# A change to a kernel

A Trainium2 kernel in raw Bass. Each change is traced through the code before it is run; then its result is given, and at the end why.

## The inputs

From the reference program:

~~~python
D_MODEL = 1024
BATCH = 1
SEQ = 512
DEPTH = 4
CHUNK = 64
N_META = 16
N_MIXERS = 3
N_POOL_LAYERS = (DEPTH + 2) // 3
N_DIFF_LAYERS = (DEPTH + 1) // 3
N_CONV_LAYERS = DEPTH // 3
POOL_WINDOWS = (2, 4, 8, 16)
POOL_GROUP = D_MODEL // len(POOL_WINDOWS)
DA_HEADS = 8
DA_HEAD_DIM = D_MODEL // (2 * DA_HEADS)
Q_BLOCK = 128
REL_BUCKETS = 32
REL_MAX_DIST = 128
CONV_WIDTH = 31
FFN_HIDDEN = ((8 * D_MODEL + 3 * 256 - 1) // (3 * 256)) * 256
RMS_EPS = 1e-6
LN_EPS = 1e-5
SUBLN_EPS = 1e-5
kernel_name = 'hybrid_pool_diffattn_conformer_trunk'
_drawn_inputs = setup_inputs
def setup_inputs(seed: int = 0) -> dict:
    key = jax.random.key(seed)
    ks = jax.random.split(key, 32)
    D, F = D_MODEL, FFN_HIDDEN
    return {
        'x': _normal(ks[0], (BATCH, SEQ, D), 1.0),
        'meta_tokens': _normal(ks[1], (N_META, D), 1.0),
        'norm_mix_g': 1.0 + _normal(ks[2], (DEPTH, D), 0.05),
        'norm_ffn_g': 1.0 + _normal(ks[3], (DEPTH, D), 0.05),
        'final_norm_g': 1.0 + _normal(ks[4], (D,), 0.05),
        'rel_bias_table': _normal(ks[5], (REL_BUCKETS, DA_HEADS), 0.5),
        'pool_w': _normal(ks[6], (N_POOL_LAYERS, len(POOL_WINDOWS), POOL_GROUP, POOL_GROUP), POOL_GROUP ** -0.5),
        'pool_b': _normal(ks[7], (N_POOL_LAYERS, D), 0.02),
        'pool_scale': 0.5 + _normal(ks[8], (N_POOL_LAYERS, D), 0.05),
        'attn_w_qkv': _normal(ks[9], (N_DIFF_LAYERS, D, 3 * D), D ** -0.5),
        'attn_w_o': _normal(ks[10], (N_DIFF_LAYERS, D, D), D ** -0.5),
        'attn_lambda_q1': _normal(ks[11], (N_DIFF_LAYERS, DA_HEAD_DIM), 0.1),
        'attn_lambda_k1': _normal(ks[12], (N_DIFF_LAYERS, DA_HEAD_DIM), 0.1),
        'attn_lambda_q2': _normal(ks[13], (N_DIFF_LAYERS, DA_HEAD_DIM), 0.1),
        'attn_lambda_k2': _normal(ks[14], (N_DIFF_LAYERS, DA_HEAD_DIM), 0.1),
        'attn_subln_g': 1.0 + _normal(ks[15], (N_DIFF_LAYERS, 2 * DA_HEAD_DIM), 0.05),
        'conv_w_in': _normal(ks[16], (N_CONV_LAYERS, D, 2 * D), D ** -0.5),
        'conv_b_in': _normal(ks[17], (N_CONV_LAYERS, 2 * D), 0.02),
        'conv_dw_w': _normal(ks[18], (N_CONV_LAYERS, CONV_WIDTH, D), CONV_WIDTH ** -0.5),
        'conv_dw_b': _normal(ks[19], (N_CONV_LAYERS, D), 0.02),
        'conv_ln_g': 1.0 + _normal(ks[20], (N_CONV_LAYERS, D), 0.05),
        'conv_ln_b': _normal(ks[21], (N_CONV_LAYERS, D), 0.02),
        'conv_w_out': _normal(ks[22], (N_CONV_LAYERS, D, D), D ** -0.5),
        'conv_b_out': _normal(ks[23], (N_CONV_LAYERS, D), 0.02),
        'ffn_w_gate': _normal(ks[24], (DEPTH, D, F), D ** -0.5),
        'ffn_w_up': _normal(ks[25], (DEPTH, D, F), D ** -0.5),
        'ffn_w_down': _normal(ks[26], (DEPTH, F, D), F ** -0.5),
    }
def setup_inputs(seed=0):
    import zlib
    import numpy as np
    out = dict(_drawn_inputs(seed))
    spreads = {}
    factors = {'conv_b_in': 6.062, 'conv_dw_b': 3.624, 'conv_ln_b': 6.416, 'conv_b_out': 4.35}
    for name, (base, spread) in spreads.items():
        noise = np.random.default_rng([zlib.crc32(name.encode()), seed]).standard_normal(out[name].shape)
        drawn = base * np.exp(spread * noise) if base else spread * noise
        out[name] = __import__('jax').numpy.asarray(drawn.astype(out[name].dtype))
    for name, factor in factors.items():
        out[name] = (out[name] * factor).astype(out[name].dtype)
    return out
~~~

## The kernel

This version passes the check below. Parts that the changes do not touch are left out, as marked.

~~~python
import math
from contextlib import ExitStack
import numpy as np
import concourse.bass as bass
from concourse import mybir
F32 = mybir.dt.float32
F32R = mybir.dt.float32r
I32 = mybir.dt.int32
ALU = mybir.AluOpType
ACT = mybir.ActivationFunctionType
ds = bass.ds
P = 128
D = 1024
SEQ = 512
META = 16
TOK = META + SEQ
HALF = TOK // 2
NB = D // P
PAIRS = NB // 2
# ... lines 20 to 25 left out
TAPS = 31
TENSOR_TAPS = 13
UPAD = TAPS - 1
WINDOWS = (2, 4, 8, 16)
EDGE = max(WINDOWS)
# ... lines 31 to 38 stand in the diff
FIRST0 = BAND0 + CUT - OVER + WIDE
LOW0 = FIRST0 + CUT
BANDS = LOW0 + EDGE
QT = SEQ // P
RMS_EPS, LN_EPS, SUBLN_EPS = 1e-6, 1e-5, 1e-5
LAM_INIT = 0.8 - 0.6 * math.exp(-0.3 * 1)
SLOT = 1024
# ... lines 46 to 52 left out
SUB = SLOT // 2
# ... lines 54 to 62 left out
(ROW_MIX, ROW_FFN, ROW_POOL_B, ROW_POOL_S, ROW_CONV_IN, ROW_DW, ROW_DWB, ROW_LNG, ROW_LNB,
 ROW_CONV_OUT, ROW_SUBLN) = 0, 4, 8, 10, 12, 14, 45, 46, 47, 48, 49
ROWS = 50
(R_POOL0, R_FFN0, R_ATTN, R_FFN1, R_CONV, R_LN, R_FFN2, R_POOL3, R_FFN3, R_FINAL) = range(10)
# ... lines 67 to 72 stand in the diff
def t5_bucket(rel):
    half, exact = BUCKETS // 2, BUCKETS // 4
# ... lines 75 to 94 left out
    for layer in range(4):
        if layer in (0, 3):
# ... lines 97 to 117 left out
class Memory:
    def __init__(self, nc, ctx):
# ... lines 120 to 122 left out
        ctx.enter_context(nc.sbuf_tensor("arena", [P, words], F32))
# ... lines 124 to 126 left out
        self.y_hi = new("y_hi", [P, NB * TOK], F32R)
# ... lines 128 to 131 left out
        self.ident = new("ident", [P, P])
        self.ones = new("ones", [P, P])
        self.vec = new("vec", [P, NB * ROWS])
# ... lines 135 to 140 stand in the diff
        self.tok_i = new("tok_i", [P, 8], I32)
        self.lam_s = new("lam_s", [P, 8])
        self.neg_lam = self.lam_s[:, 4:5]
        self.sub_gain = self.lam_s[:, 5:6]
# ... lines 145 to 147 left out
        self.z_hi = new("z_hi", [P, TILES, D], F32R)
# ... lines 149 to 151 left out
        self.x_square = new("x_square", [P, NB * TOK])
        self.lam_rows = new("lam_rows", [P, 4, HEAD_DIM])
        self.lam_prod = new("lam_prod", [P, HEAD_DIM])
        self.table = new("table", [HEADS, BUCKETS])
        self.rel = new("rel", [HEADS, REL_PITCH])
        self.vec_rows = new("vec_rows", [ROWS, D])
        self.x_rows = new("x_rows", [P, TILES, D])
# ... lines 159 to 222 left out
        self.cv_square = new("cv_square", [P, NB * TOK])
# ... lines 224 to 233 left out
        new = Placer(nc, y_at, end)
        self.out_rows = new("out_rows", [P, QT, D])
# ... lines 236 to 242 stand in the diff
        self.rel_once_out = sem("rel_once_out")
        self.rel_out = sem("rel_out")
# ... lines 245 to 248 left out
        self.vec_ready = sem("vec_ready")
# ... lines 250 to 255 stand in the diff
        self.lo_ready = sem("lo_ready")
        self.tile_used = sem("tile_used")
        self.h_ready = sem("h_ready")
        self.sumsq_ready = sem("sumsq_ready")
# ... lines 260 to 292 left out
        self.turned = sem("turned")
# ... lines 294 to 303 left out
        self.square_ready = sem("square_ready")
# ... lines 305 to 339 left out
def wait(eng, sem, value):
    if not (isinstance(value, int) and value <= 0):
        eng.wait_ge(sem, value)
# ... lines 343 to 349 stand in the diff
    if isinstance(h, int) and h == 1:
# ... lines 351 to 363 left out
def trunk(nc, a, out):
    cols, first = plan()
    tiles = len(cols)
    ctx = ExitStack()
# ... lines 368 to 373 stand in the diff
        bands_dram = nc.dram_tensor("bands_scratch", [P, 4, BANDS], F32, kind="Internal").ap()
        rel_dram = nc.dram_tensor("rel_scratch", [HEADS, P, REL_PITCH], F32, kind="Internal").ap()
        def vec_col(row, block):
            return m.vec[:, ds(block * ROWS + row, 1)]
        def blk(t, d, t0=0, n=TOK):
            return t[:, ds(d * TOK + t0, n)]
        def halves(ap, half=HALF):
            return ap if half == SEQ else ap.rearrange("p (b n) -> p b n", b=2)
# ... lines 382 to 386 left out
        def raw_of(kind, c0, c1):
            at = 2 * SLOT * (kind == "up")
# ... lines 389 to 403 left out
            return 2 * pair_of(layer, q) + (kind == "up")
# ... lines 405 to 415 stand in the diff
                              (ROW_LNB, "conv_ln_b"), (ROW_CONV_OUT, "conv_b_out")):
                n = a[name].shape[0]
# ... lines 418 to 424 stand in the diff
                sp.dma_start(m.w_raw[:, slot, at_col:at_col + width].rearrange("p (k c) -> p k c", k=src.shape[1]),
                             src).then_inc(raw_in[slot], 16)
            def free(off, i, per):
                if off >= SLOTS:
                    sp.wait_ge(s.lo_ready, off + i * per - SLOTS + 1)
# ... lines 430 to 450 left out
            def load_ffn(layer):
                wg, wu, wd = (a[name][layer] for name in ("ffn_w_gate", "ffn_w_up", "ffn_w_down"))
                part0, down0 = first[f"part{layer}"], first[f"down{layer}"]
                def load_product_pair(i, q):
                    f0 = HEAD_F + 2 * q
                    for slot, (w, f) in enumerate(((wg, f0 + 1), (wg, f0), (wu, f0 + 1), (wu, f0))):
                        if q in (0, 2 * MID_PARTS):
                            sp.wait_ge(s.lo_ready, i * 4 + (part0 + 2 * q + slot + 1))
                        else:
                            sp.wait_ge(s.op_lo, i * 12 + 3 * (2 * pair_of(layer, q) - 1 + slot // 2))
                        load(slot, 0, 4, columns(w, 0, D, i * (4 * P) + f * P), 0, SLOT)
                def load_part(i, j):
                    for c in range(4):
                        if j == 0:
                            free(part0 + c, 0, 4)
                        else:
                            sp.wait_ge(s.op_lo, i * 12 + 3 * (2 * pair_of(layer, 2 * j) - 1 + c // 2))
# ... lines 468 to 477 left out
                for d in range(NB):
                    if d < 4:
                        sp.wait_ge(s.op_lo, 3 * (2 * pair_of(layer, FFN_PAIRS) - 1 + d // 2))
# ... lines 481 to 484 left out
            for n, name in enumerate(("attn_lambda_q1", "attn_lambda_k1", "attn_lambda_q2", "attn_lambda_k2")):
                sp.dma_start(m.lam_rows[:, n, :], a[name].to_broadcast([P, HEAD_DIM])).then_inc(s.lam_in, 16)
            with nc.allow_non_contiguous_dma(reason="256 values, once"):
                sp.dma_start(m.table[:, :], a["rel_bias_table"].rearrange("b h -> h b")).then_inc(s.table_in, 16)
# ... lines 489 to 503 left out
            sp.wait_ge(s.tile_used, tiles)
            sp.dma_start(m.gain_rows[:, :], a["final_norm_g"].rearrange("(o n) -> o n", o=1).to_broadcast([P, D]))\
                .then_inc(s.gain_in, 16)
            for i in range(QT):
                sp.wait_ge(s.out_ready, i + 1)
                sp.dma_start(out[0, i * P:(i + 1) * P, :], m.out_rows[:, i, :]).then_inc(s.out_done, 16)
            sp.wait_ge(s.out_done, 16 * QT)
        @block.gpsimd
        def _(pool):
            pool.memset(m.vec_rows[:, :], 0.0).then_inc(s.vec_zeroed, 1)
# ... lines 514 to 540 left out
            diagonal = m.ident[:, :].rearrange("p (o c) -> p o c", o=1).to_broadcast([P, 4, P])
            for at in (BAND0, FIRST0):
                t = m.bands_raw[:, :, at:at + P]
                e = pool.tensor_tensor(t, t, diagonal, ALU.subtract)
            e.then_inc(s.band_built, 1)
            def sum_squares(r, hn):
                wait(pool, s.token_sums, r)
                wait(pool, s.rstd_sums, spreads(r))
                if r not in SUMS_OF_SQUARES:
# ... lines 550 to 566 stand in the diff
                last = pool.tensor_copy(m.rel[:, i0:i0 + n], m.table[:, b:b + 1].to_broadcast([HEADS, n]))
            pool.drain().then_inc(s.rel_ready, 1)
            sum_squares(R_FFN0, H_POOL0)
            sum_squares(R_ATTN, H_FFN0)
# ... lines 571 to 609 left out
            with pool.Fori(0, NB - 1) as d:
                pool.wait_ge(s.cv_ready, d + 1)
                pool.tensor_tensor(m.cv_sum[:, :], m.cv_sum[:, :], blk(m.cv, d), ALU.add).then_inc(s.cv_summed, 1)
# ... lines 613 to 621 left out
        def _(pe):
# ... lines 623 to 631 left out
            def sum_tokens(r, starts=(0, 128, 256, 384, TOK - P), bank=7):
                pe.wait_ge(s.sumsq_ready, NB * (pool_sums(r) + 1))
# ... lines 634 to 640 left out
            def sum_squares(r, square, between=None):
                nth = SUMS_OF_PAIRS.index(r)
                for j in range(PAIRS):
                    if between and j > 0:
                        between()
                    pe.wait_ge(s.square_pairs, PAIRS * nth + j + 1)
# ... lines 647 to 656 left out
            def pool_layer(name, which, r, yn, hn):
                t0 = first[name]
                def rows_times_weights(i):
# ... lines 660 to 663 left out
                    if i == 4:
                        pe.wait_ge(s.z_ready, TILES * which + 1)
                    for g in range(4):
                        if i == 0:
                            pe.wait_ge(s.lo_ready, t0 + g + 1)
                            pe.wait_ge(s.y_ready, NB * yn + 2 * g + 2)
                        out = ps[0:rows, base + g // 2, (g % 2) * 256:(g % 2 + 1) * 256]
                        for k in range(2):
                            at = (2 * g + k) * TOK + TILE_STARTS[i]
# ... lines 673 to 679 left out
                pe.wait_ge(s.h_ready, NB * hn)
# ... lines 681 to 691 left out
            def windows(d, which, hn):
                g, base = d // 2, 4 + 2 * (d % 2)
                low, high = ps[:, base, CUT:512], ps[:, base + 1, 0:WIDE]
                def z_of(i):
                    if d == 0 and i in (0, TILES - 1):
                        pe.wait_ge(s.z_ready, TILES * which + max(i + 1, TILES - 1))
                    return [t[0:TILE_ROWS[i], i, d * P:(d + 1) * P] for t in (m.z_hi, m.z_lo)]
                if d >= 2:
                    pe.wait_ge(s.h_ready, NB * hn + d - 1)
                hi, lo = z_of(0)
# ... lines 702 to 708 stand in the diff
                        mm = pe.matmul(out[:, c0:c1], z, m.bands[0:TILE_ROWS[i], g, at:at + c1 - c0],
                                       start=i == 2 and n == 0, stop=i in (1, 4) and n == 1)
                mm.then_inc(s.pooled, 1)
            def convolve(c, par):
                pe.wait_ge(s.taps_ready, c + 1)
                pe.wait_ge(s.u_lo_ready, c + 1)
                for tap in range(TENSOR_TAPS):
                    for n, (w, u) in enumerate(((m.tap_hi, m.u_hi), (m.tap_hi, m.u_lo), (m.tap_lo, m.u_hi))):
# ... lines 717 to 721 left out
            def pair_layer(name, n, e0, r, yn, hn, t0, half, conv=False, pooled=None):
                tile0 = first[name]
                def head_by_blocks():
                    if pooled is None:
                        pe.wait_ge(s.h_ready, NB * hn + 4)
# ... lines 727 to 730 left out
                    for k in range(NB):
                        pe.wait_ge(s.y_ready, NB * yn + k + 1)
# ... lines 733 to 740 left out
                def pairs(i, head, pars=range(2)):
                    for par in pars:
# ... lines 743 to 745 left out
                        elif head:
                            pe.wait_ge(s.h_ready, NB * hn + 7 + par)
                        else:
                            pe.wait_ge(s.pairs_read, i * 2 + (e0 + par - 1))
                        for c in range(2):
# ... lines 751 to 758 left out
                            for k in range(NB):
                                if head and par == 0 and c == 0:
                                    pe.wait_ge(s.y_ready, NB * yn + k + 1)
# ... lines 762 to 764 left out
                            if head and par == 0:
                                if c == 0:
                                    pe.wait_ge(s.h_ready, NB * (hn + 1))
# ... lines 768 to 781 left out
            def out_layer(name, hn, x_hi, x_lo, split, per_round, ready, ready0, entry, t0=0, half=HALF):
                tile0 = first[name]
                per = per_round * len(split)
                def round_of(i, head):
                    for g in range(per_round):
# ... lines 787 to 789 left out
                        else:
                            pe.wait_ge(s.h_ready, i * per_round + (NB * hn + g - 1))
# ... lines 792 to 825 left out
            def ffn(layer, r, yn, hn, t0=0, half=HALF, pooled=None):
# ... lines 827 to 832 left out
                def products(i, q, kind):
# ... lines 834 to 837 left out
                    def product(sub, t, bank):
                        for k in range(4):
                            at = sub * SUB + k * P
# ... lines 841 to 899 left out
                def down():
# ... lines 901 to 974 left out
            def weights_times_v(h):
                parts = [(0, META, m.wtm_hi[:, 0:QT, :].rearrange("p j e -> p (j e)"),
                          m.wtm_lo[:, 0:QT, :].rearrange("p j e -> p (j e)"), 0)]
                for i in range(QT):
                    row, cols_i = (i, slice(i * P, QT * P)) if i < QT - 1 else (1, slice(0, P))
# ... lines 980 to 1004 left out
            def attn_out(g, k):
                tile = first["attn_out"] + g
                if k == 0:
                    pe.wait_ge(s.lo_ready, tile + 1)
                    if g == 0:
                        pe.wait_ge(s.qkv_read, 3 * HEADS)
                    elif g == 1:
                        pe.wait_ge(s.scores_read, 5 * HEADS - 1)
                    elif g == 2:
                        pe.wait_ge(s.o_copied, HEADS)
                    elif g == 3:
                        pe.wait_ge(s.o_normed, HEADS)
                    elif g >= 4:
                        pe.wait_ge(s.h_ready, NB * H_ATTN + g - 3)
                pe.wait_ge(s.o_lo_ready, k + 1)
                mm = chunk(2 * (g % 4), HALF, tile % SLOTS, k * P, operand(m.o_hi, k, 0, HALF),
                           operand(m.o_lo, k, 0, HALF), k == 0, k == HEADS - 1)
                if k == HEADS - 1:
                    mm.then_inc(s.tile_used, 1)
            def turn_last_weights(h):
# ... lines 1025 to 1027 left out
                pe.transpose(ps[:, 6, P:2 * P], m.weights_meta[:, :], m.ident[:, :]).then_inc(s.turned, 1)
            def attention_step(h, par, proj, mid, old):
# ... lines 1030 to 1044 left out
                if proj and isinstance(h, int) and h == 0:
                    pe.wait_ge(s.h_ready, NB * (H_FFN0 + 1))
# ... lines 1047 to 1071 left out
                if mid:
                    banks67_free(h, "w01")
                    turn_weights(h1, (0, 1)).then_inc(s.turned, 1)
# ... lines 1075 to 1086 left out
                if mid:
                    banks67_free(h, "w2")
                    turn_weights(h1, (2,)).then_inc(s.turned, 1)
            def attention_end():
# ... lines 1091 to 1096 left out
                pe.wait_ge(s.lo_ready, first["attn_out"] + 3)
# ... lines 1098 to 1101 left out
                for k in range(2, HEADS - 1):
                    attn_out(2, k)
                banks67_free(HEADS + 1, "o")
                spread_factors(h2)
                for g in range(3):
                    attn_out(g, HEADS - 1)
                for g in range(3, NB):
# ... lines 1109 to 1128 stand in the diff
            attention_step(0, 0, True, False, False)
            attention_step(1, 1, True, True, False)
            with pe.Fori(1, HEADS // 2) as i:
# ... lines 1132 to 1135 left out
            ffn(1, R_FFN1, Y_FFN1, H_ATTN)
            pair_layer("conv_in", NB, 2 * HEAD_F, R_CONV, Y_CONV, H_FFN1, 0, HALF, conv=True)
# ... lines 1138 to 1159 left out
            pe.wait_ge(s.h_ready, NB * (H_FFN3 + 1))
            for i in range(QT):
                if i == 3:
                    pe.wait_ge(s.rstd_ready, R_FINAL + 1)
# ... lines 1164 to 1179 left out
        def _(act):
# ... lines 1181 to 1187 left out
                act.activation(m.w_hi[:, slot, 0:n], m.w_raw[:, slot, 0:n], ACT.Copy).then_inc(s.hi_ready, 1)
            def y_hi(d, hn, yn, row, t0, n):
# ... lines 1190 to 1195 stand in the diff
                    act.activation(blk(square, d), blk(src, d), ACT.Square).then_inc(s.square_ready, 1)
            def rounds(name, groups, per_group, n_rounds, epilogue, peel=False, early=0):
                tiles_of = ahead(name, groups, per_group, n_rounds)
                per_round = groups // n_rounds
                def one(i, last, ahead=0):
                    for g in range(per_round):
                        for t, n in tiles_of(last, g):
                            if not (last and g < early):
                                split_hi(t + ahead, i, per_round * per_group, n)
                        epilogue(i * per_round + g)
                if peel:
                    one(0, False, early)
                if int(peel) < n_rounds - 1:
                    with act.Fori(int(peel), n_rounds - 1) as i:
                        one(i, False)
                one(n_rounds - 1, True)
            def pool_layer(name, which, r, y_in, hn, yn, row):
# ... lines 1213 to 1215 left out
                if name == "pool0":
                    act.wait_ge(s.vec_ready, 1)
                    for d in range(NB):
                        y_hi(d, H_IN, Y_POOL0, ROW_MIX + 0, 0, TOK)
                    act.wait_ge(s.band_built, 1)
                    act.activation(m.bands[:, :, 0:LOW0], m.bands_raw[:, :, :], ACT.Copy).then_inc(s.band_hi_ready, 1)
# ... lines 1222 to 1228 stand in the diff
                if name == "pool0":
                    act.wait_ge(s.band_ready, 1)
                    act.dma_start(bands_dram, m.bands[:, :, :].bitcast(F32)).then_inc(s.bands_out, 16)
                act.wait_ge(s.tok_ready, which + 1)
                for i in range(TILES):
                    if i < TILES - 1:
                        act.wait_ge(s.z_done, (TILES - 1) * which + i + 1)
                    else:
                        act.wait_ge(s.tile_used, tile0 + 4)
# ... lines 1238 to 1243 stand in the diff
                    y_hi(d, hn, yn, row, 0, TOK)
                    act.activation(blk(m.x_square, d), blk(m.h, d), ACT.Square).then_inc(s.square_ready, 1)
                if name == "pool0":
                    act.wait_ge(s.rel_ready, 1)
                    act.dma_start(rel_once, m.rel[:, :]).then_inc(s.rel_once_out, 16)
            def ffn(layer, hn, yn, row, t0=0, n=TOK):
                f0, hw = HEAD_F * layer, n // 2
                part0, down0 = first[f"part{layer}"], first[f"down{layer}"]
                def factor_hi(dst, src):
                    act.activation(dst, src, ACT.Copy).then_inc(s.t_hi_ready, 1)
                def pair(f):
# ... lines 1255 to 1261 left out
                    act.activation(blk(m.hid_hi, f, t0, n), m.hid[:, 0:n], ACT.Copy).then_inc(s.hid_hi_ready, 1)
# ... lines 1263 to 1333 left out
                def down_tiles():
                    act.wait_ge(s.products, PRODUCTS * (2 * pair_of(layer, FFN_PAIRS) - 1))
                    for c in range(2):
# ... lines 1337 to 1344 stand in the diff
                act.wait_ge(s.scores_read, h * 5 + (j + 1))
                for c in range(2):
                    e = act.activation(m.scores[0:rows, c, 0:keys], m.scores[0:rows, c, 0:keys], ACT.Exp,
                                       bias=m.neg_max[0:rows, c:c + 1], accum_out=m.row_sum[0:rows, 5 * c + j:5 * c + j + 1])
                e.then_inc(s.exps_ready, 1)
            def weights_hi(h, what, j0, j1):
                act.wait_ge(s.turned, turn_number(h, what) + 1)
# ... lines 1352 to 1360 left out
            def copy_rows(h):
                act.wait_ge(s.pv_done, h + 1)
                wait(act, s.o_lo_ready, h)
                wait(act, s.o_guessed, h)
# ... lines 1365 to 1367 left out
                act.activation(m.o_sq[:, :], m.o_raw[:, :], ACT.Square).then_inc(s.o_squares, 1)
            def o_hi(h):
                act.wait_ge(s.o_normed, h + 1)
                act.activation(blk(m.o_hi, h), m.o_raw[:, :], ACT.Copy).then_inc(s.o_hi_ready, 1)
            def attention_step(h, proj, mid, old):
# ... lines 1373 to 1386 left out
                if mid:
                    act.wait_ge(s.turned, turn_number(h, "v") + 1)
# ... lines 1389 to 1406 left out
                if proj:
                    wait(act, s.scores_done, h * 5)
                    for c, (hi, x) in enumerate(((m.q_hi, m.q), (m.k_hi, m.k))):
# ... lines 1410 to 1413 left out
                    exponentials(h1, 4)
# ... lines 1415 to 1422 stand in the diff
            for t in range(2):
                split_hi(t, 0, 0, cols[t])
            pool_layer("pool0", 0, R_POOL0, Y_POOL0, H_POOL0, Y_FFN0, ROW_FFN + 0)
            act.wait_ge(s.lam_sums, 1)
            act.activation(m.lam_s[:, 2:4], m.lam_s[:, 0:2], ACT.Exp).then_inc(s.lam_exps, 1)
# ... lines 1428 to 1431 left out
            ffn(0, H_FFN0, Y_ATTN, ROW_MIX + 1)
# ... lines 1433 to 1435 left out
            with act.Fori(3, HEADS) as h:
# ... lines 1437 to 1443 stand in the diff
                conv_parity[0] += 1
                wait(act, s.conv_done, c - 1)
                for tap in range(TENSOR_TAPS):
                    for dst, w in ((m.tap_hi, m.vec_hi), (m.tap_lo, m.vec_lo)):
                        e = act.activation(dst[:, par, tap, :], m.ident[:, :], ACT.Copy,
                                           scale=w[:, ds(c * ROWS + (ROW_DW + tap), 1)].bitcast(F32))
                e.then_inc(s.taps_ready, 1)
                act.wait_ge(s.pairs_read, c + (2 * HEAD_F + 1))
                act.activation(m.cv_sig[:, :], m.cv_gate[:, :], ACT.Sigmoid, bias=vec_col(ROW_CONV_IN + 1, c))\
# ... lines 1453 to 1463 left out
            for c in range(NB):
                act.wait_ge(s.cv_scaled, c + 1)
                act.activation(blk(m.cv, c), blk(m.cv, c), ACT.Silu, scale=vec_col(ROW_LNG, c),
                               bias=vec_col(ROW_LNB, c)).then_inc(s.cv_silu_ready, 1)
                act.wait_ge(s.cv_silu_ready, c + 1)
                act.activation(blk(m.cv_hi, c), blk(m.cv, c), ACT.Copy).then_inc(s.cv_hi_ready, 1)
            def conv_out(d):
                y_hi(d, H_CONV, Y_FFN2, ROW_FFN + 2, 0, TOK)
                act.activation(blk(m.cv_square, d), blk(m.h, d), ACT.Square).then_inc(s.square_ready, 1)
# ... lines 1473 to 1479 stand in the diff
                if n == 0:
# ... lines 1481 to 1485 left out
            def y_lo(d, yn, row, t0, n):
                dve.wait_ge(s.y_hi_ready, d + (NB * yn + 1))
# ... lines 1488 to 1504 left out
            def add_squares(r, j, square):
                dve.wait_ge(s.square_ready, squares_before(r) + 2 * j + 2)
                a, b = blk(square, 2 * j), blk(square, 2 * j + 1)
                dve.tensor_tensor(a, a, b, ALU.add).then_inc(s.square_pairs, 1)
            def rstd_of(r, eps, n=5, spread=True):
# ... lines 1510 to 1529 left out
                dve.tensor_copy(halves(m.rstd[:, :]), banks(6, HALF)).then_inc(s.rstd_ready, 1)
                dve.drain()
            def rounds(name, groups, per_group, n_rounds, epilogue, before=None, early=0, first_part=None):
                tiles_of = ahead(name, groups, per_group, n_rounds)
                per_round = groups // n_rounds
                def one(i, last, head=False):
                    for g in range(per_round):
                        if first_part and early:
                            first_part(i * per_round + g)
                        for t, n in tiles_of(last, g):
                            if not (last and g < early):
                                split_lo(t + (early if head else 0), i, per_round * per_group, n)
                        if first_part and not early:
                            first_part(i * per_round + g)
                        if head and g == 0 and before:
                            before()
                        epilogue(i * per_round + g)
                begin = 0
                if before or early:
                    one(0, False, True)
                    begin = 1
                if begin < n_rounds - 1:
                    with dve.Fori(begin, n_rounds - 1) as i:
                        one(i, False)
                one(n_rounds - 1, True)
            def pool_layer(name, which, r, yn, hn, row):
                tile0 = first[name]
                def add_windows(d):
# ... lines 1558 to 1561 left out
                    dve.scalar_tensor_tensor(out=blk(m.h, d), in0=means, scalar=vec_col(ROW_POOL_S + which, d),
                                             in1=blk(m.h, d), op0=ALU.mult, op1=ALU.add).then_inc(s.h_ready, 1)
                for c in (2, 3):
                    split_lo(tile0 + c, 0, 0, cols[tile0 + c])
                if name == "pool0":
                    for d in range(NB):
                        y_lo(d, Y_POOL0, ROW_MIX + 0, 0, TOK)
                    dve.wait_ge(s.band_hi_ready, 1)
                    dve.tensor_tensor(m.bands[:, :, LOW0:BANDS], m.bands_raw[:, :, FIRST0:FIRST0 + EDGE],
# ... lines 1571 to 1576 stand in the diff
                    two = [t[0:n, i, :].rearrange("p (b n) -> p b n", b=2) for t in (m.z_lo, m.z_hi)]
                    dve.scalar_tensor_tensor(out=two[0], in0=ps[0:n, base:base + 2, :], scalar=m.tok_r[0:n, i:i + 1],
# ... lines 1579 to 1587 left out
            def out_rounds(name, per_group, n_rounds, half, t0, bank_bias, yn, row, sets=(0, 4), early=0):
                def add(d):
# ... lines 1590 to 1599 left out
                    e.then_inc(s.h_ready, 1)
                def low(d):
# ... lines 1602 to 1605 left out
            def ffn(layer, r, yn, row, t0=0, half=HALF):
# ... lines 1607 to 1617 left out
                def factor_lo(nth, first_t, n_t, src):
                    dve.wait_ge(s.t_hi_ready, 4 * layer + nth)
                    at = (slice(None), slice(first_t, first_t + n_t) if n_t > 1 else first_t, slice(None), slice(0, hw))
                    dve.tensor_tensor(m.t_lo[at], src, m.t_hi[at].bitcast(F32), ALU.subtract).then_inc(s.t_ready, 1)
                def factors_first():
                    low, high = x_blocks(True, hw), x_blocks(False, hw)
# ... lines 1624 to 1627 left out
                def factors_second():
                    low, high = x_blocks(True, hw), x_blocks(False, hw)
# ... lines 1630 to 1633 left out
                    dve.tensor_tensor(low[:, 0], high[:, 1], low[:, 0], ALU.subtract).then_inc(s.x_made, 1)
# ... lines 1635 to 1657 left out
                def operands_lo(i, q, kind, step):
                    mat = matrix_of(layer, q, kind)
                    c0, c1, sub = ((1, 4, 0), (2, 4, 3), (0, 2, 5))[step - 1]
                    hi, lo = ring[kind]
                    at = slice(sub * SUB, (sub + c1 - c0) * SUB)
# ... lines 1663 to 1677 left out
                def add_c11(i, q, kind):
                    dst, at = (m.gate4, 0) if kind == "gate" else (m.up4, HALF)
# ... lines 1680 to 1811 left out
            def weights_lo(h, what, j0, j1):
# ... lines 1813 to 1815 left out
                at = (slice(None), slice(0, keys), slice(j0 * P, (j1 + 1) * P))
# ... lines 1817 to 1824 left out
            def guess_factors(h, step):
                dve.wait_ge(s.turned, turn_number(step, "sums") + 1)
                dve.scalar_tensor_tensor(out=m.o_x[:, :], in0=ps[:, 6, 0:QT + 1], scalar=1.0 / P,
                                         in1=m.row_eps[:, :], op0=ALU.mult, op1=ALU.add).then_inc(s.turned_lo, 1)
# ... lines 1829 to 1833 left out
            def norm_rows(h, step):
                dve.wait_ge(s.turned, turn_number(step, "o") + 1)
# ... lines 1836 to 1850 left out
            def attention_step(h, par, proj, mid, old):
# ... lines 1852 to 1908 left out
                    split_lo(t0 + 5, h, 4, SLOT)
# ... lines 1910 to 1935 stand in the diff
                                     in1=m.lam_s[:, 2:3], op0=ALU.add, op1=ALU.subtract)
            ffn(0, R_FFN0, Y_ATTN, ROW_MIX + 1)
# ... lines 1938 to 1941 left out
            with dve.Fori(2, HEADS // 2) as i:
# ... lines 1943 to 1956 left out
            def conv_block(c):
# ... lines 1958 to 1967 left out
                dve.scalar_tensor_tensor(out=m.cv_u[:, UPAD:], in0=m.cv_a[:, :], scalar=vec_col(ROW_CONV_IN, c),
                                         in1=m.cv_sig[:, :], op0=ALU.add, op1=ALU.mult).then_inc(s.u_ready, 1)
# ... lines 1970 to 2012 left out
            for c in range(NB):
                dve.tensor_tensor(blk(m.cv, c), blk(m.cv, c), m.rstd[:, :], ALU.mult).then_inc(s.cv_scaled, 1)
# ... lines 2015 to 2046 left out
~~~

## The check

Each version is built for the chip and then run in the instruction-level simulator with its race detector on. The run must end, and the outputs must be finite and agree with the reference within bounds. A version can fail by a data race, a semaphore race, a deadlock, NaN or inf, wrong values, a read of memory that it has not written, or a refusal by the build. The simulator fills memory that was never written with NaN and refuses most reads of bytes that still belong to an earlier tile.

## Change 1, to the kernel above

~~~diff
--- before.py
+++ after.py
@@ -31,8 +31,9 @@
 CUT = 2 * P
 OVER = CUT - EDGE + 1
 TILES = 5
-TILE_STARTS = (0, P, OVER, OVER + P, OVER + 2 * P)
-TILE_ROWS = (P, P, P, P, TOK - OVER - 2 * P)
+LAST = 32
+TILE_STARTS = (0, P, OVER, OVER + P, TOK - LAST)
+TILE_ROWS = (P, P, P, TOK - LAST - OVER - P, LAST)
 WIDE = TOK - CUT
 BAND0 = TILE_STARTS[-1] - CUT
 BAND_N = P + EDGE
@@ -67,6 +68,7 @@
 SUMS_OF_ROWS = (R_POOL0,)
 SUMS_OF_PAIRS = (R_LN,)
 SUMS_OF_SQUARES = (R_FFN0, R_FFN2, R_FFN3)
+SUMS_OF_TWO = (R_ATTN, R_FFN1, R_CONV, R_POOL3, R_FINAL)
 (H_IN, H_POOL0, H_FFN0, H_ATTN, H_FFN1, H_CONV, H_FFN2, H_POOL3, H_FFN3) = range(9)
 (Y_POOL0, Y_FFN0, Y_ATTN, Y_FFN1, Y_CONV, Y_FFN2, Y_POOL3, Y_FFN3) = range(8)
 SPREADS = (R_FFN0, R_ATTN, R_FFN1, R_CONV, R_LN, R_FFN2, R_FFN3)
@@ -135,6 +137,7 @@
         self.rstd = new("rstd", [P, TOK])
         self.sumsq = new("sumsq", [P, TOK])
         self.square = new("square", [P, TOK])
+        self.two_squares = (self.square[:, :], self.rstd[:, :])
         self.tok_x = new("tok_x", [P, 8])
         self.tok_r = new("tok_r", [P, 8])
         self.tok_t = new("tok_t", [P, 8])
@@ -236,7 +239,6 @@
         self.gain_rows = new("gain_rows", [P, D])
 class Semaphores:
     def __init__(self, sem):
-        self.x_in = sem("x_in")
         self.vec_in = sem("vec_in")
         self.lam_in = sem("lam_in")
         self.table_in = sem("table_in")
@@ -250,6 +252,7 @@
         self.consts_ready = sem("consts_ready")
         self.rel_ready = sem("rel_ready")
         self.rows_turned = sem("rows_turned")
+        self.turned_read = sem("turned_read")
         self.lam_sums = sem("lam_sums")
         self.lam_exps = sem("lam_exps")
         self.hi_ready = sem("hi_ready")
@@ -343,7 +346,7 @@
 def pool_sums(r):
     return sum(x not in SUMS_OF_PAIRS + SUMS_OF_ROWS for x in range(r))
 def squares_before(r):
-    return NB * sum(x in SUMS_OF_PAIRS + SUMS_OF_SQUARES for x in range(r))
+    return NB * sum(x not in SUMS_OF_ROWS for x in range(r))
 def spreads(r):
     return sum(x < r for x in SPREADS)
 def turn_number(h, what):
@@ -368,6 +371,7 @@
     with ctx:
         m = Memory(nc, ctx)
         s = Semaphores(lambda name: ctx.enter_context(nc.semaphore(name)))
+        x_in = [ctx.enter_context(nc.semaphore(f"x_in{i}")) for i in range(TILES)]
         raw_in = [ctx.enter_context(nc.semaphore(f"raw_in{i}")) for i in range(SLOTS)]
         ps = ctx.enter_context(nc.psum_tensor("ps", [P, 8, 512], F32))
         rel_once = nc.dram_tensor("rel_once", [HEADS, REL_PITCH], F32, kind="Internal").ap()
@@ -405,11 +409,11 @@
         block = ctx.enter_context(nc.Block())
         @block.sync
         def _(sp):
-            sp.dma_start(m.x_rows[0:META, 0, :], a["meta_tokens"]).then_inc(s.x_in, 16)
-            sp.dma_start(m.x_rows[META:P, 0, :], a["x"][0, 0:P - META, :]).then_inc(s.x_in, 16)
+            sp.dma_start(m.x_rows[0:META, 0, :], a["meta_tokens"]).then_inc(x_in[0], 16)
+            sp.dma_start(m.x_rows[META:P, 0, :], a["x"][0, 0:P - META, :]).then_inc(x_in[0], 16)
             for i in range(1, TILES):
-                t, n = TILE_STARTS[i] - META, TILE_ROWS[i]
-                sp.dma_start(m.x_rows[0:n, i, :], a["x"][0, t:t + n, :]).then_inc(s.x_in, 16)
+                t, n = TILE_STARTS[i] - META, LAST if i == TILES - 1 else P
+                sp.dma_start(m.x_rows[0:n, i, :], a["x"][0, t:t + n, :]).then_inc(x_in[i], 16)
             sp.wait_ge(s.vec_zeroed, 1)
             for row, name in ((ROW_MIX, "norm_mix_g"), (ROW_FFN, "norm_ffn_g"), (ROW_POOL_B, "pool_b"),
                               (ROW_POOL_S, "pool_scale"), (ROW_DWB, "conv_dw_b"), (ROW_LNG, "conv_ln_g"),
@@ -418,7 +422,8 @@
                 sp.dma_start(m.vec_rows[row:row + n, :], a[name]).then_inc(s.vec_in, 16)
             sp.dma_start(m.vec_rows[ROW_CONV_IN:ROW_CONV_IN + 2, :],
                          a["conv_b_in"].rearrange("o (r n) -> (o r) n", r=2)).then_inc(s.vec_in, 16)
-            sp.dma_start(m.vec_rows[ROW_DW:ROW_DW + TAPS, :], a["conv_dw_w"][0]).then_inc(s.vec_in, 16)
+            for t, n in ((0, 16), (16, TAPS - 16)):
+                sp.dma_start(m.vec_rows[ROW_DW + t:ROW_DW + t + n, :], a["conv_dw_w"][0, t:t + n, :]).then_inc(s.vec_in, 16)
             sp.dma_start(m.vec_rows[ROW_SUBLN:ROW_SUBLN + 1, 0:P], a["attn_subln_g"]).then_inc(s.vec_in, 16)
             def load(off, i, per, src, at_col, width):
                 slot = off % SLOTS
@@ -550,17 +555,15 @@
                     pool.wait_ge(s.h_ready, NB * hn + 1)
                 pool.memset(m.sumsq[:, :], 0.0)
                 pool.drain()
-                with pool.Fori(0, NB) as d:
-                    if r in SUMS_OF_SQUARES:
-                        pool.wait_ge(s.square_ready, d + (squares_before(r) + 1))
-                        square = blk(m.cv_square if r == R_FFN2 else m.x_square, d)
-                    else:
-                        pool.wait_ge(s.h_ready, d + (NB * hn + 1))
-                        pool.tensor_tensor(m.square[:, :], blk(m.h, d), blk(m.h, d), ALU.mult)
+                with pool.Fori(0, PAIRS) as i:
+                    for par in range(2):
+                        pool.wait_ge(s.square_ready, i * 2 + (squares_before(r) + par + 1))
+                        if r in SUMS_OF_TWO:
+                            square = m.two_squares[par]
+                        else:
+                            square = blk(m.cv_square if r == R_FFN2 else m.x_square, i * 2 + par)
+                        pool.tensor_tensor(m.sumsq[:, :], m.sumsq[:, :], square, ALU.add).then_inc(s.sumsq_ready, 1)
                         pool.drain()
-                        square = m.square[:, :]
-                    pool.tensor_tensor(m.sumsq[:, :], m.sumsq[:, :], square, ALU.add).then_inc(s.sumsq_ready, 1)
-                    pool.drain()
             pool.wait_ge(s.table_in, 16)
             pool.memset(m.rel[:, REL_N:], 0.0)
             for i0, n, b in bucket_runs():
@@ -702,7 +705,7 @@
                 pe.matmul(low, hi, m.bands[:, g, FIRST0:FIRST0 + CUT], start=True, stop=False)
                 pe.matmul(low, lo, m.bands[:, g, FIRST0:FIRST0 + CUT], start=False, stop=False)
                 pe.matmul(low[:, 0:EDGE], hi, m.bands[:, g, LOW0:BANDS], start=False, stop=False)
-                for i, out, c0, c1 in ((1, low, 0, CUT), (2, high, 0, WIDE), (3, high, 0, WIDE), (4, high, 0, WIDE)):
+                for i, out, c0, c1 in ((1, low, P, CUT), (2, high, 0, WIDE), (3, high, OVER + P - CUT - 1, CUT), (4, high, WIDE - LAST, WIDE)):
                     hi, lo = z_of(i)
                     at = BAND0 + c0 + (CUT if i > 1 else 0) - TILE_STARTS[i]
                     for n, z in enumerate((hi, lo)):
@@ -1109,20 +1112,23 @@
                     for k in range(HEADS):
                         attn_out(g, k)
             pe.wait_ge(s.consts_ready, 1)
-            pe.wait_ge(s.x_in, 16 * (TILES + 1))
-            for d in range(NB):
-                wait(pe, s.h_ready, d - 2)
-                for i, t in enumerate(TILE_STARTS):
-                    n = OVER - P if i == 1 else TILE_ROWS[i]
-                    at = 512 - OVER + t if t < OVER else t - OVER
-                    mm = pe.transpose(ps[:, 2 * (d % 3) + (t >= OVER), at:at + n], m.x_rows[0:n, i, d * P:(d + 1) * P],
-                                      m.ident[0:n, 0:n])
+            for _ in range(10):
+                pe.matmul(ps[:, 6, 0:P], m.ones[:, :], m.ones[:, :], start=True, stop=True)
+            for i, n in enumerate(TILE_ROWS):
+                pe.wait_ge(x_in[i], 32 if i == 0 else 16)
+                if i >= 3:
+                    pe.wait_ge(s.turned_read, i - 2)
+                for d in range(NB):
+                    mm = pe.transpose(ps[:, 2 * (i % 3) + d // 4, (d % 4) * P:(d % 4) * P + n],
+                                      m.x_rows[0:n, i, d * P:(d + 1) * P], m.ident[0:n, 0:n])
                 mm.then_inc(s.rows_turned, 1)
-            pe.wait_ge(s.vec_in, 16 * 11)
+            pe.wait_ge(s.vec_in, 16 * 12)
             for d in range(NB):
                 mm = pe.transpose(ps[:, 7, d * ROWS:(d + 1) * ROWS], m.vec_rows[:, d * P:(d + 1) * P],
                                   m.ident[0:ROWS, 0:ROWS])
             mm.then_inc(s.rows_turned, 1)
+            for _ in range(14):
+                pe.matmul(ps[:, 6, 0:P], m.ones[:, :], m.ones[:, :], start=True, stop=True)
             pe.wait_ge(s.vec_ready, 1)
             pool_layer("pool0", 0, R_POOL0, Y_POOL0, H_POOL0)
             ffn(0, R_FFN0, Y_FFN0, H_POOL0, pooled=0)
@@ -1190,6 +1196,10 @@
                 act.wait_ge(s.h_ready, d + (NB * hn + 1))
                 act.activation(blk(m.y_hi, d, t0, n), blk(m.h, d, t0, n), ACT.Copy, scale=vec_col(row, d))\
                    .then_inc(s.y_hi_ready, 1)
+            def square_of(r, hn, d, par):
+                act.wait_ge(s.h_ready, d + (NB * hn + 1))
+                act.wait_ge(s.sumsq_ready, d + (NB * pool_sums(r) - 1))
+                act.activation(m.two_squares[par], blk(m.h, d), ACT.Square).then_inc(s.square_ready, 1)
             def squares(ready, ready0, src, square):
                 for d in range(NB):
                     act.wait_ge(ready, ready0 + d + 1)
@@ -1222,7 +1232,7 @@
                 else:
                     act.wait_ge(s.token_sums, r + 1)
                 act.wait_ge(s.vec_bias_ready, 1)
-                for d in range(NB):
+                def add_bias(d):
                     act.wait_ge(s.y_ready, NB * y_in + d + 1)
                     act.activation(blk(m.h, d), blk(m.h, d), ACT.Identity, bias=m.pool_bs[:, which, d:d + 1])\
                        .then_inc(s.h_biased, 1)
@@ -1238,6 +1248,9 @@
                     base, n = 2 * (i % 4), TILE_ROWS[i]
                     act.activation(m.z_hi[0:n, i, :].rearrange("p (b n) -> p b n", b=2), ps[0:n, base:base + 2, :],
                                    ACT.Copy, scale=m.tok_r[0:n, i:i + 1]).then_inc(s.z_hi_ready, 1)
+                    if i < TILES - 1:
+                        add_bias(2 * i)
+                        add_bias(2 * i + 1)
                 for c in (4, 5):
                     split_hi(tile0 + c, 0, 0, cols[tile0 + c])
                 for d in range(NB):
@@ -1337,8 +1350,13 @@
                         split_hi(down0 + c, 0, 0, LAST_F * P)
                 product_pair(0, FFN_PAIRS - 1, 2 * LAST_PAIRS - 2, down_tiles, nothing, nothing)
                 mixed_hi(0, FFN_PAIRS - 1, 2 * LAST_PAIRS - 2)
-                rounds(f"down{layer}", NB, 1, 2,
-                       lambda d: None if row is None else y_hi(d, hn, yn, row, 0, TOK))
+                blocks = [0]
+                def high(d):
+                    if row is not None:
+                        y_hi(d, hn, yn, row, 0, TOK)
+                    square_of((R_ATTN, R_CONV, R_POOL3, R_FINAL)[layer], hn, d, blocks[0] % 2)
+                    blocks[0] += 1
+                rounds(f"down{layer}", NB, 1, 2, high)
             def exponentials(h, j):
                 rows = P if j < QT else META
                 keys = META + (j + 1) * P if j < QT else META
@@ -1415,8 +1433,8 @@
                 if old and not mid:
                     o_hi(h2)
             act.wait_ge(s.tok_cleared, 1)
-            act.wait_ge(s.x_in, 16 * (TILES + 1))
             for i, n in enumerate(TILE_ROWS):
+                act.wait_ge(x_in[i], 32 if i == 0 else 16)
                 e = act.activation(m.row_squares[0:n, i, :], m.x_rows[0:n, i, :], ACT.Square,
                                    accum_out=m.tok_x[0:n, i:i + 1])
             e.then_inc(s.token_sums, 1)
@@ -1437,7 +1455,12 @@
                 attention_step(h, True, True, True)
             attention_step(HEADS, False, True, True)
             attention_step(HEADS + 1, False, False, True)
-            rounds("attn_out", NB, 1, 2, lambda d: y_hi(d, H_ATTN, Y_FFN1, ROW_FFN + 1, 0, TOK), True, 2)
+            blocks = [0]
+            def attn_out(d):
+                y_hi(d, H_ATTN, Y_FFN1, ROW_FFN + 1, 0, TOK)
+                square_of(R_FFN1, H_ATTN, d, blocks[0] % 2)
+                blocks[0] += 1
+            rounds("attn_out", NB, 1, 2, attn_out, True, 2)
             ffn(1, H_FFN1, Y_CONV, ROW_MIX + 2)
             def conv_gate(c):
                 par = conv_parity[0] % 2
@@ -1473,7 +1496,7 @@
             rounds("conv_out", NB, 1, 2, conv_out, True, 2)
             ffn(2, H_FFN2, Y_POOL3, ROW_MIX + 3)
             pool_layer("pool3", 1, R_POOL3, Y_POOL3, H_POOL3, Y_FFN3, ROW_FFN + 3)
-            ffn(3, None, None, None, META, SEQ)
+            ffn(3, H_FFN3, None, None, META, SEQ)
         @block.vector
         def _(dve):
             def split_lo(t, i, per, n):
@@ -1571,6 +1594,15 @@
                                       m.bands[:, :, FIRST0:FIRST0 + EDGE].bitcast(F32), ALU.subtract)\
                        .then_inc(s.band_ready, 1)
                 rstd_of(r, RMS_EPS, TILES, False)
+                if name == "pool0":
+                    dve.wait_ge(s.lam_in, 16 * 4)
+                    for n in range(2):
+                        dve.drain()
+                        e = dve.tensor_tensor_reduce(out=m.lam_prod[:, :], in0=m.lam_rows[:, 2 * n, :],
+                                                     in1=m.lam_rows[:, 2 * n + 1, :], scale=1.0, scalar=0.0, op0=ALU.mult,
+                                                     op1=ALU.add, accum_out=m.lam_s[:, n:n + 1])
+                    e.then_inc(s.lam_sums, 1)
+                    dve.tensor_scalar(m.sub_gain[:, :], vec_col(ROW_SUBLN, 0), 1.0 - LAM_INIT, None, ALU.mult)
                 for i in range(TILES):
                     base, n = 2 * (i % 4), TILE_ROWS[i]
                     dve.wait_ge(s.z_hi_ready, TILES * which + i + 1)
@@ -1910,26 +1942,24 @@
                 if old and not mid:
                     norm_rows(h2, h)
                     o_lo(h2)
-            for d in range(NB):
-                dve.wait_ge(s.rows_turned, d + 1)
-                turned = ps[:, 2 * (d % 3):2 * (d % 3) + 2, :].rearrange("p b n -> p (b n)")[:, 512 - OVER:512 - OVER + TOK]
-                dve.tensor_copy(blk(m.h, d), turned).then_inc(s.h_ready, 1)
+            for i, n in enumerate(TILE_ROWS):
+                dve.wait_ge(s.rows_turned, i + 1)
+                seen = CUT - OVER if i == 2 else 0
+                at = TILE_STARTS[i] + seen
+                for b in range(2):
+                    e = dve.tensor_copy(m.h[:, 4 * b * TOK:4 * (b + 1) * TOK].rearrange("p (d t) -> p d t", d=4)[:, :, at:at + n - seen],
+                                        ps[:, 2 * (i % 3) + b, :].rearrange("p (d t) -> p d t", d=4)[:, :, seen:n])
+                if i < TILES - 1:
+                    e.then_inc(s.turned_read, 1)
+            e.then_inc(s.h_ready, NB)
             for t in range(2):
                 split_lo(t, 0, 0, cols[t])
-            dve.wait_ge(s.rows_turned, NB + 1)
+            dve.wait_ge(s.rows_turned, TILES + 1)
             dve.tensor_copy(m.vec[:, :], ps[:, 7, 0:NB * ROWS]).then_inc(s.vec_ready, 1)
             dve.drain()
             by_block = m.vec[:, :].rearrange("p (d r) -> p r d", d=NB)
             dve.tensor_tensor(m.pool_bs[:, :, :], by_block[:, ROW_POOL_B:ROW_POOL_B + 2, :],
                               by_block[:, ROW_POOL_S:ROW_POOL_S + 2, :], ALU.mult).then_inc(s.vec_bias_ready, 1)
-            dve.wait_ge(s.lam_in, 16 * 4)
-            for n in range(2):
-                dve.drain()
-                e = dve.tensor_tensor_reduce(out=m.lam_prod[:, :], in0=m.lam_rows[:, 2 * n, :],
-                                             in1=m.lam_rows[:, 2 * n + 1, :], scale=1.0, scalar=0.0, op0=ALU.mult,
-                                             op1=ALU.add, accum_out=m.lam_s[:, n:n + 1])
-            e.then_inc(s.lam_sums, 1)
-            dve.tensor_scalar(m.sub_gain[:, :], vec_col(ROW_SUBLN, 0), 1.0 - LAM_INIT, None, ALU.mult)
             pool_layer("pool0", 0, R_POOL0, Y_FFN0, H_POOL0, ROW_FFN + 0)
             dve.wait_ge(s.lam_exps, 1)
             dve.scalar_tensor_tensor(out=m.neg_lam[:, :], in0=m.lam_s[:, 3:4], scalar=-LAM_INIT,
~~~

### Trace

1. Hunks in order.
 - Tiles: `LAST = 32`; rows of tiles 3 and 4 and start of tile 4, hence `BAND0`, `FIRST0`, `LOW0`, `BANDS`.
 - `SUMS_OF_TWO`; `two_squares` = `square` and `rstd`.
 - `s.x_in` becomes five `x_in[i]`; `turned_read` added; `squares_before` counts all but `R_POOL0`.
 - SP: x loads per tile; `conv_dw_w` in two DMAs.
 - Pool: the sum loop takes two blocks per trip and its squares from ScalarE.
 - PE: narrower window ranges; transposes per tile in banks 0-5; filler matmuls in bank 6.
 - ScalarE: `square_of`, `add_bias` inside the z loop, `ffn(3, H_FFN3, ...)`.
 - VectorE: lambda block moved into `pool_layer`; per-tile copies into `m.h`; `h_ready` raised by `NB` at once.

2. Tile numbers. OVER = 256-16+1 = 241. Starts are 0, 128, 241, 369, 496; rows are 128, 128, 128, 528-32-241-128 = 127, and 32. Coverage from 241: 241..368, 369..495, 496..527, with no hole. BAND0 = 496-256 = 240, FIRST0 = 240+256-241+272 = 527, LOW0 = 783, BANDS = 799.

3. Could a narrowed window drop a contribution? The column for token t and row r is 240 + t - start, and it is nonzero only for t - start between r and r+15.
 - Tile 1, `P, CUT`: tokens 128..255, at = 240+128-128 = 240, 128 columns. Earlier tokens get nothing from tile 1.
 - Tile 2: at = 240+256-241 = 255, 272 columns, ending at 527 = FIRST0 exactly. It opens all of `high` with start.
 - Tile 3: c0 = 241+128-256-1 = 112, c1 = 256; at = 240+112+256-369 = 239, ending at 383. The last nonzero column is 240+126+15 = 381, so it is covered.
 - Tile 4: c0 = 240, c1 = 272; at = 240+240+256-496 = 240, tokens 496..527.
 `low` is opened over all 256 columns by the FIRST0 matmul, so tile 1 adds onto set bits. Widths 128, 272, 144, 32 are even. An odd band offset is not new: tile 1 had 241-128 = 113. The building lines of `bands_raw` are left out; BAND_N is still 144, and 384..526 lies clear of both bands. The sums are the same.

4. Loads. Tile 3 loads 128 rows of x from 353 to 480, tile 4 loads 480..511. `x_in[0]` gets two DMAs, and its readers wait for the full 32; the others wait for 16. The Trainium skill (DMA: Bandwidth & Descriptors) warns that an intermediate value of a shared semaphore proves nothing; the full total is used here. vec_in: eight rows by name, conv_b_in, two for dw, subln make 12, and PE waits for 16*12. dw rows 0..15 and 16..30 make 31.

5. Transposes. Tile i uses banks 2*(i%3) and the next: 0/1, 2/3, 4/5, 0/1, 2/3. Each block takes 128 columns, four blocks to a 512-column bank. Tile 3 waits `turned_read >= 1`, tile 4 waits `>= 2`; VectorE raises it on the b=1 copy, after b=0 in its strict FIFO. Could bank 0 be overwritten while being read? Tile 0's increment comes after both copies, so no. Destinations: tile 2 has seen = 15, at = 256, 113 columns to 368; tile 3 has 369..495; tile 4 496..527. All 528 columns of each block are written before `h_ready` becomes 8. The vec transposes use bank 7, the fillers bank 6; `rows_turned` reaches 6 = TILES+1. PE waits `vec_ready`, which follows every copy, before pool0 takes banks 0 and 1 again.

6. Is `e.then_inc(s.h_ready, NB)` legal? The Trainium skill's overview lists increments of 1 for compute semaphores. Whether 8 is refused on a VectorE instruction is not shown by any printed line. The value waits of d+1 up to 8 are all met by the jump. This stays a small build risk.

7. Fillers read `m.ones`. `consts_ready` is waited just before; its increment line is left out. The results in bank 6 are never read.

8. ScalarE row sums: tile 3 squares 127 rows, so `tok_x[127, 3]` keeps the value that `tok_cleared` vouches for. z uses 127 rows, and `m.bands[0:TILE_ROWS[i]]` uses the same 127.

9. `square_ready` counts. Writers in ScalarE order: FFN0 (pool0), ATTN (ffn 0), FFN1 (attn_out), CONV (ffn 1), LN, FFN2 (conv_out), POOL3 (ffn 2), FFN3 (pool3), FINAL (ffn 3). Each gives 8. `squares_before`: FFN0 0, ATTN 8, FFN1 16, CONV 24, LN 32, FFN2 40, POOL3 48, FFN3 56, FINAL 64. Pool trip i=0 waits base+1 and base+2, i=3 base+7 and base+8. They agree.

10. Buffer reuse. `square_of` for R_ATTN has pool_sums = 1: d=0 waits 7, d=1 waits 8, d=2 waits 9 (block 0 summed), d=7 waits 14 (block 5 summed). For R_FFN1 d=0 waits 15: block 6, the last of the R_ATTN blocks in `square`, is done. Parity: `rounds` traces four groups per body, so 0..3 in the loop body and 4..7 after it; g and d keep the same parity. attn_out is peeled, also 4+4.

11. Does a square land in `rstd` while its factor is needed? Block 1's write waits `h_ready` of the down or output round. VectorE issues those adds after its products, and its FIFO puts the rstd reads before. Most of the remaining readers' lines are left out. The next rstd write follows `rstd_of`, which needs PE's token sums, which wait `sumsq_ready` for all eight, so Pool has read both buffers. That loop is ordered in both directions.

12. Could the new wait on Pool form a cycle? Pool starts a sum after `token_sums` and `rstd_sums` of the previous norm and the first new `h_ready`; none of these depends on ScalarE's later blocks. Block 0 needs only old sums. Progress holds. For layer 3, H_FFN3 gives valid waits, and the META columns of h hold old finite values.

13. `add_bias` runs 2i, 2i+1 for i = 0..3, all eight blocks, after `token_sums` for pool3 and `y_ready` of each block. VectorE produces those y before `rstd_of`. z tile 4 comes after every bias, so nothing in the z chain waits on a later one.

14. Lambda block: `lam_in` 64 is waited on before the reads, drains separate the two reductions, and ScalarE reads the sums only after `lam_sums`, past its own pool0. `lam_rows` is placed beside `z_hi`, `x_square` and `table`, which live through pool0, so the later read meets no printed overwrite.

15. Forecast: no fault follows from the printed lines. The riskiest access is the square written into `m.rstd`, closed by `act.wait_ge(s.h_ready, ...)` on one side and the `sumsq_ready` chain on the other. The increment of 8 and unseen users of `rstd` remain as residual doubt.

Verdict before the run: it passes the check (chance of passing: 80 in 100).

### Result

The version passed the check. It also gave the right result on a Trainium2 chip.

## Why change 1 passed

A near version failed with a data race:

~~~text
RaceCondition: Single-core race (core 0)
WRITE(h_49) without proper synchronization with prior op WRITE(h_49) which is DVE instruction #3, but this WRITE is only synchronized with DVE instructions through #0.
Prior Instruction I-15174 : DVE TensorCopy wait:S[rows_turned]>=2 out=[dt.float32@h_49_set+128:[[4224, 128], [528, 4], [1, 128]]] in=[dt.float32@ps_set+1024:[[4096, 128], [1, 512]]] 
Current Instruction I-15177 : DVE TensorCopy wait:S[rows_turned]>=3 out=[dt.float32@h_49_set+241:[[4224, 128], [528, 4], [1, 128]]] in=[dt.float32@ps_set+2048:[[4096, 128], [1, 512]]] 
~~~

From that version to this one:

~~~diff
--- before.py
+++ after.py
@@ -1945,8 +1945,9 @@
             for i, n in enumerate(TILE_ROWS):
                 dve.wait_ge(s.rows_turned, i + 1)
-                at = TILE_STARTS[i]
+                seen = CUT - OVER if i == 2 else 0
+                at = TILE_STARTS[i] + seen
                 for b in range(2):
-                    e = dve.tensor_copy(m.h[:, 4 * b * TOK:4 * (b + 1) * TOK].rearrange("p (d t) -> p d t", d=4)[:, :, at:at + n],
-                                        ps[:, 2 * (i % 3) + b, :].rearrange("p (d t) -> p d t", d=4)[:, :, 0:n])
+                    e = dve.tensor_copy(m.h[:, 4 * b * TOK:4 * (b + 1) * TOK].rearrange("p (d t) -> p d t", d=4)[:, :, at:at + n - seen],
+                                        ps[:, 2 * (i % 3) + b, :].rearrange("p (d t) -> p d t", d=4)[:, :, seen:n])
                 if i < TILES - 1:
                     e.then_inc(s.turned_read, 1)
~~~

The easiest place to break is VectorE's copying of turned tiles into `m.h`. `TILE_STARTS` gives tile 1 columns 128..255 and tile 2 columns 241..368, so 15 token columns are turned twice. The passing version sets `seen = CUT - OVER if i == 2 else 0`, which is 256 - 241 = 15. Tile 2 then writes from 256, for 128 - 15 = 113 columns, to 368. With 0..127, 369..495 and 496..527, every column of each block has one writer.

The near version lacks `seen`. Its message names the pair: output offset 128 from PSUM offset 1024 (bank 2, tile 1, b = 0), and offset 241 from 2048 (bank 4, tile 2, b = 0). Both write 241..255 in four blocks. The second waits only for `rows_turned`, a PE signal, and the message says it is synchronized with DVE only through #0, while the earlier write is #3.

The deciding rule is the message's: two VectorE writes to the same bytes need a synchronization, and queue order alone does not count. The Trainium skill (VectorE: DVE Perf Modes) calls the pipeline drain "**not** a data-visibility fence" and measures stale read-after-write; it gives no write-after-write result. Before the change each block of `m.h` was filled by one copy, and tile 1 was turned with only `OVER - P` = 113 rows, so nothing was written twice. The near version on a chip: not run.

The trace in hindsight. The forecast was right. Step 5 decided it by writing down tile 2's destination, "seen = 15, at = 256, 113 columns to 368", yet it never asked why 15 columns are skipped or whether two VectorE copies could meet in `m.h`. Its other closure, "after b=0 in its strict FIFO", rests on the increment of the later copy, which PE waits for; the near run had no wait between its two VectorE copies and shows that the checker does not take queue order alone as protection between two overlapping writes. Step 7 rested on the left-out increment of `consts_ready`, step 8 on the left-out lines behind `tok_cleared`, and step 11 on left-out readers of `rstd`. The pass settles step 6: the build accepts an increment of `NB` = 8 on a VectorE copy, and the chip run was right with it.

To carry over. When whole-block copies become per-tile copies and the tiles overlap, list the destination range of every copy and check that no two share a column, even when one VectorE queue issues them all.
